# A change to a kernel

A Trainium2 kernel in Tile for eight cores. Each change is traced through the code before it is run; then its result is given, and at the end why.

## The inputs

From the reference program:

~~~python
D_MODEL = 1024
BATCH = 1
SEQ = 1024
DEPTH = 2
N_MIXERS = 2
HEAD_DIM_A = 64
DIL_GROUPS = ((128, 1), (512, 4), (2048, 16))
HEADS_PER_GROUP_A = 6
N_HEADS_A = HEADS_PER_GROUP_A * len(DIL_GROUPS)
WIDTH_A = N_HEADS_A * HEAD_DIM_A
N_BUCKETS = 32
T5_MAX_DISTANCE = 1024
N_HEADS_B = 16
QK_NOPE_DIM = 64
QK_ROPE_DIM = 32
V_HEAD_DIM = 64
Q_LORA_RANK = 256
KV_LORA_RANK = 128
WIDTH_B = N_HEADS_B * V_HEAD_DIM
IN_B = Q_LORA_RANK + KV_LORA_RANK + QK_ROPE_DIM + WIDTH_B
ROPE_THETA = 10000.0
Q_BLOCK = 128
DEPTH_A = (DEPTH + N_MIXERS - 1) // N_MIXERS
DEPTH_B = DEPTH // N_MIXERS
DEEPNORM_ALPHA = (2.0 * DEPTH) ** 0.25
DEEPNORM_BETA = (8.0 * DEPTH) ** -0.25
LN_EPS = 1e-5
RMS_EPS = 1e-6
NEG_INF = -1e30
kernel_name = "hybrid_dilated_mla_encoder"
_drawn_inputs = setup_float32
def setup_float32(seed: int = 0) -> dict:
    key = jax.random.key(0)
    ks = jax.random.split(key, 20)
    nrm = jax.random.normal
    D = D_MODEL
    x = nrm(ks[0], (BATCH, SEQ, D), jnp.float32)
    c = nrm(ks[1], (BATCH, D), jnp.float32)
    rel_bias = 0.2 * nrm(ks[2], (N_BUCKETS, N_HEADS_A), jnp.float32)
    ada_w = 0.5 * D ** -0.5 * nrm(ks[3], (DEPTH, D, 3 * D), jnp.float32)
    ada_b = 0.02 * nrm(ks[4], (DEPTH, 3 * D), jnp.float32)
    ln_g = 1.0 + 0.05 * nrm(ks[5], (DEPTH, D), jnp.float32)
    ln_b = 0.02 * nrm(ks[6], (DEPTH, D), jnp.float32)
    a_w_in = D ** -0.5 * nrm(ks[7], (DEPTH_A, D, 4 * WIDTH_A), jnp.float32)
    a_w_in = a_w_in.at[:, :, 2 * WIDTH_A:3 * WIDTH_A].multiply(DEEPNORM_BETA)
    a_w_out = DEEPNORM_BETA * WIDTH_A ** -0.5 * nrm(ks[8], (DEPTH_A, WIDTH_A, D), jnp.float32)
    b_w_in = D ** -0.5 * nrm(ks[9], (DEPTH_B, D, IN_B), jnp.float32)
    b_q_norm = 1.0 + 0.05 * nrm(ks[10], (DEPTH_B, Q_LORA_RANK), jnp.float32)
    b_w_uq = Q_LORA_RANK ** -0.5 * nrm(ks[11], (DEPTH_B, Q_LORA_RANK, N_HEADS_B * (QK_NOPE_DIM + QK_ROPE_DIM)), jnp.float32)
    b_kv_norm = 1.0 + 0.05 * nrm(ks[12], (DEPTH_B, KV_LORA_RANK), jnp.float32)
    b_w_ukv = KV_LORA_RANK ** -0.5 * nrm(ks[13], (DEPTH_B, KV_LORA_RANK, N_HEADS_B, QK_NOPE_DIM + V_HEAD_DIM), jnp.float32)
    b_w_ukv = b_w_ukv.at[..., QK_NOPE_DIM:].multiply(DEEPNORM_BETA).reshape(
        DEPTH_B, KV_LORA_RANK, N_HEADS_B * (QK_NOPE_DIM + V_HEAD_DIM))
    b_w_out = DEEPNORM_BETA * WIDTH_B ** -0.5 * nrm(ks[14], (DEPTH_B, WIDTH_B, D), jnp.float32)
    return {"x": x, "c": c, "rel_bias": rel_bias, "ada_w": ada_w, "ada_b": ada_b,
            "ln_g": ln_g, "ln_b": ln_b, "a_w_in": a_w_in, "a_w_out": a_w_out,
            "b_w_in": b_w_in, "b_q_norm": b_q_norm, "b_w_uq": b_w_uq, "b_kv_norm": b_kv_norm,
            "b_w_ukv": b_w_ukv, "b_w_out": b_w_out}
def setup_float32(seed=0):
    import zlib
    import numpy as np
    out = dict(_drawn_inputs(seed))
    spreads = {}
    factors = {'c': 4.708,
     'rel_bias': 8.0,
     'ada_w': 4.559,
     'ada_b': 8.0,
     'a_w_in': 8.0,
     'a_w_out': 8.0,
     'b_w_in': 5.026,
     'b_q_norm': 8.0,
     'b_w_uq': 8.0,
     'b_kv_norm': 8.0,
     'b_w_ukv': 3.494,
     'b_w_out': 5.159}
    for name, (base, spread) in spreads.items():
        noise = np.random.default_rng([zlib.crc32(name.encode()), seed]).standard_normal(out[name].shape)
        drawn = base * np.exp(spread * noise) if base else spread * noise
        out[name] = __import__('jax').numpy.asarray(drawn.astype(out[name].dtype))
    for name, factor in factors.items():
        out[name] = (out[name] * factor).astype(out[name].dtype)
    return out
def setup_inputs():
    return {k: jnp.asarray(v).astype(jnp.bfloat16) for k, v in setup_float32(0).items()}
~~~

## The kernel

This version passes the check below. Parts that the changes do not touch are left out, as marked.

~~~python
import math
import numpy as np
import ml_dtypes
from concourse import mybir
import concourse.bass as bass
ACT = mybir.ActivationFunctionType
ALU = mybir.AluOpType
AX = mybir.AxisListType
BF = mybir.dt.bfloat16
F32 = mybir.dt.float32
F16 = mybir.dt.float16
ALPHA = 4.0 ** 0.25
LN_EPS = 1e-5
RMS_EPS = 1e-6
YS = 2.0 ** -6
# ... lines 16 to 24 left out
    base = np.where(rel > 0, half, 0)
# ... lines 26 to 52 left out
def kernel(tc, ins, outs):
    nc = tc.nc
    out = outs[0]
    pid = nc.sync.partition_id()
    r = pid % 4
    a = pid // 4
    V, A, G, PE = nc.vector, nc.scalar, nc.gpsimd, nc.tensor
    oh_d = nc.inline_tensor(_onehots(), name="oh_c")
    rope_d = nc.inline_tensor(_rope(), name="rope_c")
    edge_d = nc.inline_tensor(_edge(), name="edge_c")
    idf_d = nc.inline_tensor(np.eye(128, dtype=np.float32), name="idf_c")
    flip_d = nc.inline_tensor(np.eye(128)[::-1].astype(ml_dtypes.bfloat16), name="flip_c")
    sel = np.zeros((6, 3, 128), np.float32)
# ... lines 66 to 71 stand in the diff
        pa = pa_cm.__enter__()
        def b1(shape, dt=F32, name="b1"):
            return ps.tile(shape, dt, name=name, tag="b1", bufs=4)
        def b2(shape, dt=F32, name="b2"):
            return ps.tile(shape, dt, name=name, tag="b2", bufs=2)
        flight = []
        def big(out, in_, window=3):
            d = nc.sync.dma_start(out=out, in_=in_)
            if len(flight) >= window:
                tc.add_manual_dep(d.ins, flight[-window].ins.name,
                                  mybir.DependencyInfo(mybir.DependencyClass.Sync, mybir.DependencyReason.DATA), reason="load window")
            flight.append(d)
# ... lines 84 to 92 left out
        idf = p.tile([128, 128], F32, name="idf")
# ... lines 94 to 98 left out
        flip = pa.tile([128, 128], BF, name="flip")
        nc.scalar.dma_start(out=flip[:], in_=flip_d[:, :])
        AXW = p.tile([128, 14848], BF, name="AXW", tag="AXW")
        aw = AXW[:, 0:6144].rearrange("p (l k f) -> p l k f", l=2, k=8)
        xr = AXW[:, 6144:10240].rearrange("p (t f) -> p t f", t=4)
        bf_ = AXW[:, 10240:14848].rearrange("p (s f) -> p s f", s=18)
# ... lines 105 to 108 left out
        x0 = ins["x"][0]
# ... lines 110 to 115 left out
        edge = pa.tile([128, 256], BF, name="edge")
        nc.scalar.dma_start(out=edge[:], in_=edge_d[bass.ds(nc.scalar.partition_id(), 1), :].to_broadcast([128, 256]))
        wv_ = ins["a_w_in"][0].rearrange("(k p) f -> p k f", p=128)
        w0 = [None] * 4
        wc = [None] * 4
        W1 = p.tile([128, 4, 8, 384], BF, name="W1", tag="W1")
        W2 = p.tile([128, 4, 8, 384], BF, name="W2", tag="W2")
        def ld_c(i):
            wc[i] = (W1 if i < 2 else W2)[:, 2 * (i % 2)]
            for h in range(2):
                big(wc[i][:, 4 * h:4 * h + 4], wv_[:, 4 * h:4 * h + 4, bass.ds(a * 384 + (1152 * i + 384), 384)])
        def ld_0(i):
            w0[i] = (W1 if i < 2 else W2)[:, 2 * (i % 2) + 1]
            for h in range(2):
                big(w0[i][:, 4 * h:4 * h + 4], wv_[:, 4 * h:4 * h + 4, 1152 * i:1152 * i + 384])
        idb = p.tile([128, 128], BF, name="idb")
# ... lines 132 to 137 stand in the diff
        A.activation(out=th[:], in_=cT[:], func=ACT.Tanh, scale=0.5)
        sc32 = pa.tile([128, 8], F32, name="sc32")
        V.scalar_tensor_tensor(out=sc32[:], in0=th[:], scalar=1.0, in1=cT[:], op0=ALU.add, op1=ALU.mult)
        sc2 = pa.tile([128, 8, 2], F16, name="sc2")
        V.tensor_scalar(out=sc2[:, :, 0], in0=sc32[:], scalar1=0.5, scalar2=None, op0=ALU.mult)
        V.scalar_tensor_tensor(out=sc2[:, :, 1], in0=sc32[:], scalar=0.5, in1=sc2[:, :, 0], op0=ALU.mult, op1=ALU.subtract)
# ... lines 144 to 146 left out
        V.tensor_copy(out=rT[:], in_=rT_ps[:])
        mods = []
        def modulation(l):
            mp = b1([128, 3, 2], name="mp")
            for j in range(3):
                for k in range(8):
                    PE.matmul(mp[:, j], aw[:, l, k, 128 * j:128 * j + 128], sc2[:, k], start=(k == 0), stop=(k == 7))
            mh = p.tile([128, 3], F32, name=f"mh{l}")
            V.tensor_tensor(out=mh[:], in0=mp[:, :, 0], in1=rT[:, 3 * l:3 * l + 3], op=ALU.add)
            mm = p.tile([128, 3], F32, name=f"mm{l}")
            V.tensor_tensor(out=mm[:], in0=mp[:, :, 1], in1=mh[:], op=ALU.add)
            M = p.tile([128, 8, 3], F32, name=f"M{l}")
            with tc.collective(replica_groups=GROUPS, shared_outs=[M[:]], sems=1) as cc:
                (rs,) = cc.sems
                inc = cc.remote_dma_broadcast_einops(M[:], mm[:], remote_sem=rs, repeat="R p f -> S p R f")
                cc.wait_inc(rs, inc, acquire=[M[:]])
            return M[:].rearrange("p r j -> p (r j)")
        vs = pa.tile([6, 2, 512], BF, name="vs")
        for g in range(2):
            vp = b1([6, 512], name="vp")
# ... lines 167 to 193 stand in the diff
            xt = b2([128, 4, 512], BF, name="xt")
            for kk in range(4):
# ... lines 196 to 216 stand in the diff
        def qk_project(wq, wk, qs, ks, nm):
            nq = qs.stop - qs.start
            hi, lo = [], []
            banks = [b1([128, 512], name="qk_ps") for _ in range(3)]
            for k in range(8):
                for c in range(3):
                    for (w, o0, sl, n) in ((wk, 0, ks, 256), (wq, 256, qs, nq)):
                        for part in (uh, ul):
                            PE.matmul(banks[c][:, o0:o0 + n], w[:, k, 128 * c:128 * c + 128], part[:, k, sl],
                                      start=(k == 0 and o0 == 0 and part is uh), stop=(k == 7 and part is ul),
                                      skip_group_check=True)
            for c in range(3):
                h = pa.tile([128, 256 + nq], F16, name=f"{nm}h{c}")
                l = pa.tile([128, 256 + nq], F16, name=f"{nm}l{c}")
                A.copy(out=h[:], in_=banks[c][:, 0:256 + nq])
                V.tensor_tensor(out=l[:], in0=banks[c][:, 0:256 + nq], in1=h[:], op=ALU.subtract)
                hi.append(h); lo.append(l)
            return hi, lo
        mx = p.tile([128, 18], F32, name="mx")
        nmx = p.tile([128, 18], F32, name="nmx")
        den = p.tile([128, 18], F32, name="den")
        PT = {}
        def scores(units):
# ... lines 240 to 247 left out
            for i, (slot, hh, bs, *_) in enumerate(units):
                Sb = pa.tile([128, 256], F32, name="Sb", tag="Sb", bufs=4)
                V.tensor_tensor_reduce(out=Sb[:], in0=S[:, hh, bs], in1=bias[:, slot], op0=ALU.add, op1=ALU.max,
                                       scale=1.0, scalar=-3e38, accum_out=mx[:, slot:slot + 1])
# ... lines 252 to 259 left out
        def v_project(w, sl, nm):
            vp = b1([128, 384], name="v_ps")
            for k in range(8):
                PE.matmul(vp[:], uh[:, k, sl], w[:, k], start=(k == 0), stop=(k == 7))
            h = pa.tile([128, 384], F16, name=nm + "h")
            l = pa.tile([128, 384], F16, name=nm + "l")
            A.copy(out=h[:], in_=vp[:])
            V.tensor_tensor(out=l[:], in0=vp[:], in1=h[:], op=ALU.subtract)
            return h, l
        def g_project(w, sl, nm):
            gp = b1([128, 384], name="g_ps")
            for k in range(8):
                PE.matmul(gp[:], uh[:, k, sl], w[:, k], start=(k == 0), stop=(k == 7))
            t = pa.tile([128, 384], F32, name="gth", tag="gth", bufs=2)
            A.activation(out=t[:], in_=gp[:], func=ACT.Tanh, scale=0.5)
# ... lines 275 to 323 stand in the diff
        with tc.collective(replica_groups=GROUPS, shared_outs=[st_r[:]], sems=1) as cc:
            (rs,) = cc.sems
# ... lines 326 to 334 stand in the diff
                n = 0
                for t in range(2):
                    for part in v[t]:
                        PE.matmul(op[:, j], PT[s][:, t], part[:, 64 * j:64 * j + 64], start=(n == 0), stop=(n == 3))
                        n += 1
            y = pa.tile([128, 384], F16, name=nm)
            for j, s in enumerate(slots):
                V.scalar_tensor_tensor(out=y[:, 64 * j:64 * j + 64], in0=op[:, j], scalar=rd[:, s:s + 1],
                                       in1=sg[:, 64 * j:64 * j + 64], op0=ALU.mult, op1=ALU.mult)
            return y
        ys = pa.tile([128, 8, 3, 32], F16, name="ys")
        for T in range(2):
            y = pv([6 + 6 * T + j for j in range(6)], vC, gC[T], f"yc{T}")
            yp = b1([128, 3, 128], F16, name="yp")
            for c in range(3):
                PE.transpose(yp[:, c], y[:, 128 * c:128 * c + 128], idh[:])
            A.copy(out=ys[:, 4 * T:4 * T + 4].rearrange("p S c i -> p c S i"), in_=yp[:].rearrange("p c (S i) -> p c S i", i=32))
        yr = p.tile([128, 8, 3, 32], F16, name="yr")
        with tc.collective(replica_groups=GROUPS, shared_outs=[yr[:]], sems=1) as cc:
            (rs,) = cc.sems
# ... lines 355 to 366 stand in the diff
        nm = pa.tile([6, 3, 128], F32, name="nm")
        dn = pa.tile([6, 3, 128], F32, name="dn")
        V.tensor_copy(out=nm[:, 0].rearrange("j (r i) -> j r i", r=4), in_=so_ps[:, 0].rearrange("j (i r) -> j r i", r=4))
        V.tensor_copy(out=dn[:, 0].rearrange("j (r i) -> j r i", r=4), in_=so_ps[:, 1].rearrange("j (i r) -> j r i", r=4))
        for s, d in ((0, nm), (1, dn)):
            G.tensor_copy(out=d[:, 1:3].rearrange("j g (r i) -> j (g r) i", r=4), in_=st_r[0:6, :, s])
        mn = pa.tile([6, 128], F32, name="mn")
# ... lines 374 to 396 stand in the diff
        PH = p.tile([128, 6, 1024], F32, name="PH", tag="W2")
        lnb = []
        for l in range(2):
            for nm in ("ln_g", "ln_b"):
# ... lines 401 to 414 stand in the diff
        V.tensor_tensor(out=Aa[:], in0=sc1b[:], in1=rT[:, 6:14], op=ALU.mult)
# ... lines 416 to 482 stand in the diff
            A.activation(out=junk[:, 0:n], in_=src, func=ACT.Square, accum_out=ss[:])
            rs_ = pb.tile([128, 1], F32, name="rs" + nm)
# ... lines 485 to 494 stand in the diff
        x1, x2 = kv[:, 128:144], kv[:, 144:160]
        V.tensor_tensor(out=t4[:, 0], in0=x1, in1=cs, op=ALU.mult)
        V.tensor_tensor(out=t4[:, 1], in0=x2, in1=sn, op=ALU.mult)
        V.tensor_tensor(out=t4[:, 2], in0=x2, in1=cs, op=ALU.mult)
        V.tensor_tensor(out=t4[:, 3], in0=x1, in1=sn, op=ALU.mult)
        kr32 = pb.tile([128, 32], F32, name="kr32")
        V.tensor_tensor(out=kr32[:, 0:16], in0=t4[:, 0], in1=t4[:, 1], op=ALU.subtract)
        V.tensor_tensor(out=kr32[:, 16:32], in0=t4[:, 2], in1=t4[:, 3], op=ALU.add)
        V.tensor_copy(out=kr[:, 0], in_=kr32[:])
        V.tensor_copy(out=kr[:, 1], in_=kr32[:])
        V.tensor_tensor(out=kr[:, 2], in0=kr32[:], in1=kr[:, 0], op=ALU.subtract)
        V.scalar_tensor_tensor(out=ag_s[:, 0], in0=kv[:, 0:128], scalar=rk[:], in1=gkb[:], op0=ALU.mult, op1=ALU.mult)
# ... lines 507 to 509 left out
        V.tensor_copy(out=ag_s[:, 1], in_=kT[:, 0])
        V.tensor_copy(out=ag_s[0:96, 2], in_=kT[0:96, 1])
        KV = pb.tile([128, 8, 3, 128], F16, name="KV")
        with tc.collective(replica_groups=GROUPS, shared_outs=[KV[:]], sems=1) as cc:
            (rs,) = cc.sems
# ... lines 515 to 524 stand in the diff
        cqT_ps = b1([128, 2, 2, 128], F16, name="cqT_ps")
        for s in range(2):
            for k in range(2):
                PE.transpose(cqT_ps[:, s, k], cq2[:, s, 128 * k:128 * k + 128], idh[:])
        cqT = pb.tile([128, 2, 2, 128], F16, name="cqT")
        V.tensor_copy(out=cqT[:], in_=cqT_ps[:])
# ... lines 531 to 550 left out
        for c4 in range(2):
# ... lines 552 to 558 left out
            for hh in range(2):
                dst = ql[:, 8 * c4:8 * c4 + 8].rearrange("p (c h) q -> p h c q", h=2)[:, hh]
                if hh:
                    A.activation(out=dst, in_=ql_ps[:, hh], func=ACT.Copy, scale=QS)
                else:
                    V.tensor_scalar(out=dst, in0=ql_ps[:, hh], scalar1=QS, scalar2=None, op0=ALU.mult)
# ... lines 565 to 581 stand in the diff
            qp = b1([96, 8, 128], F16, name="qp")
# ... lines 583 to 595 stand in the diff
        mB = pb.tile([128, 16], F32, name="mB")
        nB = pb.tile([128, 16], F32, name="nB")
        rB = pb.tile([128, 16], F32, name="rB")
        yb = pb.tile([128, 16, 64], F16, name="yb")
        ybT = pb.tile([128, 8, 128], F16, name="ybT")
        for g4 in range(4):
            PTg = p.tile([128, 8, 4, 128], F16, name="PTg", tag="U%d" % (g4 % 2))
            for hq in range(4):
# ... lines 604 to 612 left out
                A.activation(out=P[:].rearrange("p a b -> p (a b)"), in_=S[:].rearrange("p a b -> p (a b)"), func=ACT.Exp,
                             scale=SC, bias=nB[:, h:h + 1], accum_out=dB[:, h:h + 1])
# ... lines 615 to 621 left out
            ol = b1([128, 512], name="ol")
            for k in range(8):
                PE.matmul(ol[:], KV[:, k, 0], PTg[:, k].rearrange("p a b -> p (a b)"), start=(k == 0), stop=(k == 7))
            olT = pb.tile([128, 4, 128], F16, name="olT", tag="olT", bufs=2)
# ... lines 626 to 632 stand in the diff
            for hq in range(4):
                h = 4 * g4 + hq
                V.scalar_tensor_tensor(out=yb[:, h], in0=ov[:, hq], scalar=rB[:, h:h + 1], in1=sgb[:, 64 * h:64 * h + 64],
                                       op0=ALU.mult, op1=ALU.mult)
            yp2 = b1([128, 2, 128], F16, name="yp2")
# ... lines 638 to 648 stand in the diff
            inc = cc.remote_dma_broadcast_einops(fg[:], fo[:], remote_sem=rs, repeat="R p f -> S p R f")
            cc.wait_inc(rs, inc, acquire=[fg[:]])
        ov_ = out[0].rearrange("(R i r) c -> r i R c", R=8, r=4)
        for q in range(4):
            nc.sync.dma_start(out=ov_[q], in_=fg[32 * q:32 * q + 32])
        pb_cm.__exit__(None, None, None)
~~~

## The check

Each version is built for the chip and then run in the instruction-level simulator with its race detector on. The run must end, and the outputs must be finite and agree with the reference within bounds. A version can fail by a data race, a semaphore race, a deadlock, NaN or inf, wrong values, a read of memory that it has not written, or a refusal by the build. The simulator fills memory that was never written with NaN and refuses most reads of bytes that still belong to an earlier tile. Tile gives a tile its slot at its first write; tiles of one tag take their slots in the order in which the code first writes them, while other ready work may be reordered; a deadlock over slots is found when the kernel is built.

## Change 1, to the kernel above

~~~diff
--- before.py
+++ after.py
@@ -66,6 +66,10 @@
     for j in range(6):
         sel[j, j // 2, 64 * (j % 2):64 * (j % 2) + 64] = 1.0
     sel_d = nc.inline_tensor(sel.astype(np.float16), name="sel_c")
+    abs_ = np.zeros((4, 2, 128), np.float32)
+    abs_[0:2, 0] = 1.0
+    abs_[2:4, 1] = 1.0
+    abs_d = nc.inline_tensor(abs_, name="abs_c")
     vec_d = nc.dram_tensor("vec_d", [2, 6, 512], BF)
     with tc.sbuf_pool(name="sb", bufs=1) as p, tc.psum_pool(name="ps", bufs=1) as ps:
         pa_cm = tc.sbuf_pool(name="pa", bufs=1)
@@ -132,6 +136,12 @@
         V.tensor_copy(out=idb[:], in_=idf[:])
         idh = p.tile([128, 128], F16, name="idh")
         V.tensor_copy(out=idh[:], in_=idf[:])
+        ones = p.tile([128, 1], F32, name="ones")
+        G.memset(ones[:], 1.0)
+        ab_sel = p.tile([4, 2, 128], F32, name="ab_sel")
+        nc.scalar.dma_start(out=ab_sel[:], in_=abs_d[:, :, :])
+        st_s = pa.tile([128, 8, 2, 32], F32, name="st_s")
+        V.memset(st_s[:], 0.0)
         mhalf = p.tile([128, 1], F32, name="mhalf")
         G.memset(mhalf[:], -0.5)
         th = pa.tile([128, 8], F32, name="th")
@@ -167,27 +177,24 @@
             PE.matmul(vp[:], tb[:, g], ohs[:, g], start=True, stop=True)
             V.tensor_scalar(out=vs[:, g], in0=vp[:], scalar1=8.0, scalar2=-1e30, op0=ALU.mult, op1=ALU.max)
         nc.scalar.dma_start(out=vec_d[:, :, :].rearrange("g j i -> j g i"), in_=vs[:])
-        ld_c(0); ld_c(1)
-        for g, base, sl in ((0, 64, 0), (1, 128, 6), (1, 0, 12)):
+        ld_c(0); ld_c(1); ld_0(1); ld_0(0)
+        for n_, (g, base, sl) in enumerate(((1, 128, 6), (1, 0, 12), (0, 64, 0))):
             src = bass.AP(vec_d, g * 6 * 512 + base, [[1, 128], [512, 6], [1, 256]])
-            nc.scalar.dma_start(out=bf_[:, sl:sl + 6], in_=src)
-        ld_0(1); ld_0(0); ld_c(2); ld_0(2); ld_c(3); ld_0(3)
+            d = nc.scalar.dma_start(out=bf_[:, sl:sl + 6], in_=src)
+            tc.add_manual_dep(d.ins, flight[n_ + 1].ins.name,
+                              mybir.DependencyInfo(mybir.DependencyClass.Sync, mybir.DependencyReason.DATA), reason="load window")
+        ld_c(2); ld_c(3); ld_0(2); ld_0(3)
         big(aw[:, 1], adv[1])
         rope = p.tile([128, 64], F32, name="rope")
         nc.sync.dma_start(out=rope[:], in_=rope_d[bass.ds(pid, 1)].rearrange("o p f -> (o p) f"))
         selt = p.tile([6, 3, 128], F16, name="selt")
         nc.sync.dma_start(out=selt[:], in_=sel_d[:, :, :])
-        xres = p.tile([128, 1024], BF, name="xres")
-        xo = x0[bass.ds(pid * 128, 128), :].rearrange("(i r) c -> r i c", r=4)
-        for q in range(4):
-            nc.sync.dma_start(out=xres[32 * q:32 * q + 32], in_=xo[q])
         wo = p.tile([128, 9, 1024], BF, name="wo", tag="wo")
         wov = ins["a_w_out"][0].rearrange("(k p) f -> p k f", p=128)
         for h in range(3):
             big(wo[:, 3 * h:3 * h + 3], wov[:, 3 * h:3 * h + 3])
-        M0 = modulation(0)
-        sc1 = p.tile([128, 8], F32, name="sc1")
-        V.tensor_scalar(out=sc1[:], in0=M0[:, 8:16], scalar1=1.0, scalar2=None, op0=ALU.add)
+        xTo = p.tile([128, 8, 128], BF, name="xTo")
+        xts = []
         uh = p.tile([128, 8, 512], F16, name="uh", tag="U0")
         ul = p.tile([128, 8, 512], F16, name="ul", tag="U1")
         for k4 in range(2):
@@ -196,21 +203,20 @@
                 k = 4 * k4 + kk
                 for t in range(4):
                     PE.transpose(xt[:, kk, 128 * t:128 * t + 128], xr[:, t, 128 * k:128 * k + 128], idb[:])
+            V.tensor_copy(out=xTo[:, 4 * k4:4 * k4 + 4].rearrange("p k (r i) -> p k r i", r=4),
+                          in_=xt[:, :, 320:448].rearrange("p k (i r) -> p k r i", r=4))
+            xts.append(xt)
+        M0 = modulation(0)
+        sc1 = p.tile([128, 8], F32, name="sc1")
+        V.tensor_scalar(out=sc1[:], in0=M0[:, 8:16], scalar1=1.0, scalar2=None, op0=ALU.add)
+        for k4 in range(2):
+            xt = xts[k4]
             for kk in range(4):
                 k = 4 * k4 + kk
                 u32 = pa.tile([128, 512], F32, name="u32", tag="u32", bufs=3)
                 A.activation(out=u32[:], in_=xt[:, kk], func=ACT.Identity, scale=sc1[:, k:k + 1], bias=M0[:, k:k + 1])
                 V.tensor_copy(out=uh[:, k], in_=u32[:])
                 (V if k % 3 else G).tensor_tensor(out=ul[:, k], in0=u32[:], in1=uh[:, k], op=ALU.subtract)
-        bias = pa.tile([128, 18, 256], BF, name="bias")
-        for s in range(0, 18, 2):
-            bp = b1([128, 512], name="bp")
-            PE.matmul(bp[:], flip[:], bf_[:, s:s + 2].rearrange("p a b -> p (a b)"), start=True, stop=True)
-            if s < 6:
-                V.tensor_tensor(out=bias[:, s:s + 2], in0=bp[:].rearrange("p (a b) -> p a b", a=2),
-                                in1=edge[:].rearrange("p (o b) -> p o b", o=1).to_broadcast([128, 2, 256]), op=ALU.add)
-            else:
-                V.tensor_copy(out=bias[:, s:s + 2], in_=bp[:].rearrange("p (a b) -> p a b", a=2))
         C = slice(0, 256)
         E_ = slice(256, 512)
         O_ = slice(320, 448)
@@ -275,49 +281,32 @@
             sg = pa.tile([128, 384], F32, name=nm)
             V.scalar_tensor_tensor(out=sg[:], in0=t[:], scalar=1.0, in1=gp[:], op0=ALU.add, op1=ALU.mult)
             return sg
-        ch, cl = qk_project(wc[0], wc[1], C, C, "c")
-        oh_, ol_ = qk_project(w0[0], w0[1], O_, E_, "o")
-        K_ = slice(0, 256)
+        bias = pa.tile([128, 18, 256], BF, name="bias")
+        def make_bias():
+            for s in (6, 12, 8, 14, 10, 16, 0, 2, 4):
+                bp = b1([128, 512], name="bp")
+                PE.matmul(bp[:], flip[:], bf_[:, s:s + 2].rearrange("p a b -> p (a b)"), start=True, stop=True)
+                if s < 6:
+                    V.tensor_tensor(out=bias[:, s:s + 2], in0=bp[:].rearrange("p (a b) -> p a b", a=2),
+                                    in1=edge[:].rearrange("p (o b) -> p o b", o=1).to_broadcast([128, 2, 256]), op=ALU.add)
+                else:
+                    V.tensor_copy(out=bias[:, s:s + 2], in_=bp[:].rearrange("p (a b) -> p a b", a=2))
         def cls(c):
             scores([(6 + 6 * T + 2 * c + hh, hh, T, ch[c][:, K_], cl[c][:, K_],
                      ch[c][:, 256 + 128 * T:384 + 128 * T], cl[c][:, 256 + 128 * T:384 + 128 * T])
                     for T in range(2) for hh in range(2)])
-        own = [(2 * c + hh, hh, c % 2, oh_[c][:, K_], ol_[c][:, K_], oh_[c][:, 256:384], ol_[c][:, 256:384])
-               for c in range(3) for hh in range(2)]
+        K_ = slice(0, 256)
+        ch, cl = qk_project(wc[0], wc[1], C, C, "c")
+        make_bias()
         cls(0)
-        M1 = modulation(1)
-        vC = [v_project(wc[2], slice(128 * t, 128 * t + 128), f"vc{t}") for t in range(2)]
+        oh_, ol_ = qk_project(w0[0], w0[1], O_, E_, "o")
         cls(1)
         cls(2)
-        vO = [v_project(w0[2], slice(256 + 128 * t, 384 + 128 * t), f"vo{t}") for t in range(2)]
-        scores(own[0:4])
-        scores(own[4:6])
-        gC = [g_project(wc[3], slice(128 * t, 128 * t + 128), f"gc{t}") for t in range(2)]
-        gO = g_project(w0[3], O_, "go")
-        bwi = p.tile([128, 8, 1440], BF, name="bwi", tag="AXW")
-        bwv = ins["b_w_in"][0].rearrange("(k p) f -> p k f", p=128)
-        big(bwi[:, :, 0:416], bwv[:, :, 0:416])
-        WB = p.tile([128, 12288], BF, name="WB", tag="W1")
-        uq = WB[:, 8192:11264].rearrange("p (k h e) -> p k h e", k=2, h=16)
-        bwo = WB[:, 0:8192].rearrange("p (k f) -> p k f", k=8)
-        big(uq, ins["b_w_uq"][0].rearrange("(k p) (h e) -> p k h e", p=128, e=96))
-        ukv = p.tile([128, 16, 128], BF, name="ukv")
-        big(ukv[:], ins["b_w_ukv"][0].rearrange("p (h e) -> p h e", e=128))
-        gqb = p.tile([128, 256], BF, name="gqb")
-        nc.sync.dma_start(out=gqb[:], in_=ins["b_q_norm"][0:1, :].to_broadcast([128, 256]))
-        gkb = p.tile([128, 128], BF, name="gkb")
-        nc.sync.dma_start(out=gkb[:], in_=ins["b_kv_norm"][0:1, :].to_broadcast([128, 128]))
-        for h in range(4):
-            big(bwi[:, 2 * h:2 * h + 2, 416:1440], bwv[:, 2 * h:2 * h + 2, 416:1440])
-        bov = ins["b_w_out"][0].rearrange("(k p) f -> p k f", p=128)
-        for h in range(4):
-            big(bwo[:, 2 * h:2 * h + 2], bov[:, 2 * h:2 * h + 2])
+        M1 = modulation(1)
         st_ps = b1([6, 2, 2, 128], name="st_ps")
         for T in range(2):
             PE.transpose(st_ps[:, 0, T], nmx[:, 6 + 6 * T:12 + 6 * T], idf[:])
             PE.transpose(st_ps[:, 1, T], den[:, 6 + 6 * T:12 + 6 * T], idf[:])
-        st_s = pa.tile([128, 8, 2, 32], F32, name="st_s")
-        V.memset(st_s[:], 0.0)
         for s in range(2):
             V.tensor_copy(out=st_s[0:6, :, s], in_=st_ps[:, s].rearrange("j T (S i) -> j (T S) i", i=32))
         st_r = p.tile([128, 8, 2, 32], F32, name="st_r")
@@ -326,9 +315,15 @@
             inc = cc.remote_dma_broadcast_einops(st_r[:].rearrange("p r s i -> p r (s i)"), st_s[:].rearrange("p r s i -> p r (s i)"),
                                                  remote_sem=rs, rearrange="R p S f -> S p R f")
             cc.wait_inc(rs, inc, acquire=[st_r[:]])
+        own = [(2 * c + hh, hh, c % 2, oh_[c][:, K_], ol_[c][:, K_], oh_[c][:, 256:384], ol_[c][:, 256:384])
+               for c in range(3) for hh in range(2)]
+        vC = [v_project(wc[2], slice(128 * t, 128 * t + 128), f"vc{t}") for t in range(2)]
+        scores(own[0:4])
+        scores(own[4:6])
+        gC = [g_project(wc[3], slice(128 * t, 128 * t + 128), f"gc{t}") for t in range(2)]
         rd = p.tile([128, 18], F32, name="rd")
-        V.reciprocal(rd[:], den[:])
-        V.tensor_scalar(out=rd[:], in0=rd[:], scalar1=0.5 * YS, scalar2=None, op0=ALU.mult)
+        V.reciprocal(rd[:, 6:18], den[:, 6:18])
+        V.tensor_scalar(out=rd[:, 6:18], in0=rd[:, 6:18], scalar1=0.5 * YS, scalar2=None, op0=ALU.mult)
         def pv(slots, v, sg, nm):
             op = b1([128, 6, 64], name="o_ps")
             for j, s in enumerate(slots):
@@ -355,12 +350,6 @@
             inc = cc.remote_dma_broadcast_einops(yr[:].rearrange("p r c i -> p r (c i)"), ys[:].rearrange("p r c i -> p r (c i)"),
                                                  remote_sem=rs, rearrange="R p S f -> S p R f")
             cc.wait_inc(rs, inc, acquire=[yr[:]])
-        y = pv(list(range(6)), vO, gO, "yo")
-        yop = b1([128, 3, 128], F16, name="yp")
-        for c in range(3):
-            PE.transpose(yop[:, c], y[:, 128 * c:128 * c + 128], idh[:])
-        yoT = p.tile([128, 3, 4, 32], F16, name="yoT")
-        A.copy(out=yoT[:], in_=yop[:].rearrange("p c (i r) -> p c r i", r=4))
         so_ps = b1([6, 2, 128], name="so_ps")
         PE.transpose(so_ps[:, 0], nmx[:, 0:6], idf[:])
         PE.transpose(so_ps[:, 1], den[:, 0:6], idf[:])
@@ -374,23 +363,55 @@
         V.tensor_tensor(out=mn[:], in0=nm[:, 0], in1=nm[:, 1], op=ALU.min)
         V.tensor_tensor(out=mn[:], in0=mn[:], in1=nm[:, 2], op=ALU.min)
         df = pa.tile([6, 3, 128], F32, name="df")
-        V.tensor_tensor(out=df[:], in0=mn[:].rearrange("j (o i) -> j o i", o=1).to_broadcast([6, 3, 128]), in1=nm[:], op=ALU.subtract)
+        G.tensor_tensor(out=df[:], in0=mn[:].rearrange("j (o i) -> j o i", o=1).to_broadcast([6, 3, 128]), in1=nm[:], op=ALU.subtract)
         ex = pa.tile([6, 3, 128], F32, name="ex")
         A.activation(out=ex[:], in_=df[:], func=ACT.Exp)
-        V.tensor_tensor(out=ex[:], in0=ex[:], in1=dn[:], op=ALU.mult)
+        G.tensor_tensor(out=ex[:], in0=ex[:], in1=dn[:], op=ALU.mult)
         sm = pa.tile([6, 128], F32, name="sm")
-        V.tensor_tensor(out=sm[:], in0=ex[:, 0], in1=ex[:, 1], op=ALU.add)
-        V.tensor_tensor(out=sm[:], in0=sm[:], in1=ex[:, 2], op=ALU.add)
+        G.tensor_tensor(out=sm[:], in0=ex[:, 0], in1=ex[:, 1], op=ALU.add)
+        G.tensor_tensor(out=sm[:], in0=sm[:], in1=ex[:, 2], op=ALU.add)
         V.reciprocal(sm[:], sm[:])
         wt = pa.tile([6, 3, 128], F16, name="wt")
-        V.tensor_tensor(out=wt[:], in0=ex[:], in1=sm[:].rearrange("j (o i) -> j o i", o=1).to_broadcast([6, 3, 128]), op=ALU.mult)
-        yw = p.tile([128, 3, 3, 128], F16, name="yw")
+        G.tensor_tensor(out=wt[:], in0=ex[:], in1=sm[:].rearrange("j (o i) -> j o i", o=1).to_broadcast([6, 3, 128]), op=ALU.mult)
+        vO = [v_project(w0[2], slice(256 + 128 * t, 384 + 128 * t), f"vo{t}") for t in range(2)]
+        gO = g_project(w0[3], O_, "go")
+        V.reciprocal(rd[:, 0:6], den[:, 0:6])
+        V.tensor_scalar(out=rd[:, 0:6], in0=rd[:, 0:6], scalar1=0.5 * YS, scalar2=None, op0=ALU.mult)
+        y = pv(list(range(6)), vO, gO, "yo")
+        yop = b1([128, 3, 128], F16, name="yp")
+        for c in range(3):
+            PE.transpose(yop[:, c], y[:, 128 * c:128 * c + 128], idh[:])
+        yoT = p.tile([128, 3, 4, 32], F16, name="yoT")
+        A.copy(out=yoT[:], in_=yop[:].rearrange("p c (i r) -> p c r i", r=4))
+        bwi = p.tile([128, 8, 1440], BF, name="bwi", tag="AXW")
+        bwv = ins["b_w_in"][0].rearrange("(k p) f -> p k f", p=128)
+        big(bwi[:, :, 0:416], bwv[:, :, 0:416])
+        WB = p.tile([128, 12288], BF, name="WB", tag="W1")
+        uq = WB[:, 8192:11264].rearrange("p (k h e) -> p k h e", k=2, h=16)
+        bwo = WB[:, 0:8192].rearrange("p (k f) -> p k f", k=8)
+        big(uq, ins["b_w_uq"][0].rearrange("(k p) (h e) -> p k h e", p=128, e=96))
+        ukv = p.tile([128, 16, 128], BF, name="ukv")
+        big(ukv[:], ins["b_w_ukv"][0].rearrange("p (h e) -> p h e", e=128))
+        gqb = p.tile([128, 256], BF, name="gqb")
+        nc.sync.dma_start(out=gqb[:], in_=ins["b_q_norm"][0:1, :].to_broadcast([128, 256]))
+        gkb = p.tile([128, 128], BF, name="gkb")
+        nc.sync.dma_start(out=gkb[:], in_=ins["b_kv_norm"][0:1, :].to_broadcast([128, 128]))
+        for h in range(4):
+            big(bwi[:, 2 * h:2 * h + 2, 416:1440], bwv[:, 2 * h:2 * h + 2, 416:1440])
+        bov = ins["b_w_out"][0].rearrange("(k p) f -> p k f", p=128)
+        for h in range(4):
+            big(bwo[:, 2 * h:2 * h + 2], bov[:, 2 * h:2 * h + 2])
+        ywO = p.tile([128, 3, 128], F16, name="ywO")
+        ywC = p.tile([128, 3, 2, 128], F16, name="ywC")
+        wbs = []
         for c in range(3):
             wb = b1([128, 3, 128], name="wb")
             PE.matmul(wb[:].rearrange("p g i -> p (g i)"), selt[:, c], wt[:].rearrange("j g i -> j (g i)"), start=True, stop=True)
-            V.tensor_tensor(out=yw[:, c, 0], in0=wb[:, 0], in1=yoT[:, c].rearrange("p r i -> p (r i)"), op=ALU.mult)
-            V.tensor_tensor(out=yw[:, c, 1:3].rearrange("p g (r i) -> p (g r) i", i=32),
-                            in0=wb[:, 1:3].rearrange("p g (r i) -> p (g r) i", i=32), in1=yr[:, :, c], op=ALU.mult)
+            wbs.append(wb)
+            V.tensor_tensor(out=ywO[:, c], in0=wb[:, 0], in1=yoT[:, c].rearrange("p r i -> p (r i)"), op=ALU.mult)
+        for c in range(3):
+            V.tensor_tensor(out=ywC[:, c].rearrange("p g (r i) -> p (g r) i", i=32),
+                            in0=wbs[c][:, 1:3].rearrange("p g (r i) -> p (g r) i", i=32), in1=yr[:, :, c], op=ALU.mult)
         pa_cm.__exit__(None, None, None)
         pb_cm = tc.sbuf_pool(name="pb", bufs=1, reuse_waits="tile")
         pb = pb_cm.__enter__()
@@ -401,14 +422,8 @@
                 t = pb.tile([128, 1024], BF, name=f"{nm}{l}")
                 nc.sync.dma_start(out=t[:], in_=ins[nm][l:l + 1, :].to_broadcast([128, 1024]))
                 lnb.append(t)
-        def gate_rows(M, name, scale):
-            g_ps = b2([128, 1024], name="g_ps2")
-            for k in range(8):
-                PE.transpose(g_ps[:, 128 * k:128 * k + 128], M[:, 16 + k:17 + k].to_broadcast([128, 128]), idf[:])
-            g = PH[:, int(name[1])]
-            A.activation(out=g, in_=g_ps[:], func=ACT.Copy, scale=scale)
-            return g
-        g0 = gate_rows(M0, "g0", 1.0 / YS)
+        g0c = pb.tile([128, 8], F32, name="g0c")
+        V.tensor_scalar(out=g0c[:], in0=M0[:, 16:24], scalar1=1.0 / (YS * ALPHA), scalar2=None, op0=ALU.mult)
         sc1b = pb.tile([128, 8], F32, name="sc1b")
         V.tensor_scalar(out=sc1b[:], in0=M1[:, 8:16], scalar1=1.0, scalar2=None, op0=ALU.add)
         Aa = pb.tile([128, 8], F32, name="Aa")
@@ -416,67 +431,80 @@
         Ab = pb.tile([128, 8], F32, name="Ab")
         V.tensor_tensor(out=Ab[:], in0=sc1b[:], in1=rT[:, 14:22], op=ALU.mult)
         V.tensor_tensor(out=Ab[:], in0=Ab[:], in1=M1[:, 0:8], op=ALU.add)
-        g1 = gate_rows(M1, "g1", 1.0)
+        AB = pb.tile([128, 8, 4], F16, name="AB")
+        for i, t in ((0, Aa), (2, Ab)):
+            V.tensor_copy(out=AB[:, :, i], in_=t[:])
+            V.tensor_tensor(out=AB[:, :, i + 1], in0=t[:], in1=AB[:, :, i], op=ALU.subtract)
+        ab_l = pb.tile([4, 416], F32, name="ab_l")
+        ab_g = pb.tile([4, 1024], F16, name="ab_g")
+        for c0, n, dst in ((0, 416, ab_l[:]), (416, 512, ab_g[:, 0:512]), (928, 512, ab_g[:, 512:1024])):
+            t = b1([4, n], name="ab_ps")
+            for k in range(8):
+                PE.matmul(t[:], AB[:, k], bwi[:, k, c0:c0 + n], start=(k == 0), stop=(k == 7))
+            A.copy(out=dst, in_=t[:])
+        ABr = pb.tile([128, 2, 416], F32, name="ABr")
+        for i in range(2):
+            t = b1([128, 416], name="abr_ps")
+            PE.matmul(t[:], ab_sel[:, i], ab_l[:], start=True, stop=True)
+            A.copy(out=ABr[:, i], in_=t[:])
         ukT = pb.tile([128, 8, 128], BF, name="ukT")
         uk_ps = b1([128, 8, 128], BF, name="uk_ps")
-        ukn = pb.tile([128, 16, 64], BF, name="ukn")
+        ukn = pb.tile([128, 16, 64], BF, name="ukn", tag="ukn")
         G.tensor_copy(out=ukn[:], in_=ukv[:, :, 0:64])
         uqn = pb.tile([128, 2, 16, 64], BF, name="uqn")
         G.tensor_copy(out=uqn[:], in_=uq[:, :, :, 0:64])
         for c in range(8):
             PE.transpose(uk_ps[:, c], ukn[:, 2 * c:2 * c + 2].rearrange("p a b -> p (a b)"), idb[:])
         V.tensor_copy(out=ukT[:], in_=uk_ps[:])
-        xa = PH[:, 2]
-        G.tensor_scalar(out=xa, in0=xres[:], scalar1=ALPHA, scalar2=None, op0=ALU.mult)
-        def out_ln(lhs, w, nk, g, xa_, nm):
-            z_ps = b2([128, 1024], name="z_ps")
-            for h in range(2):
-                for k in range(nk):
-                    PE.matmul(z_ps[:, 512 * h:512 * h + 512], lhs(k), w[:, k, 512 * h:512 * h + 512], start=(k == 0), stop=(k == nk - 1))
-            z = PH[:, 3]
-            bs = pb.tile([128, 2, 6], F32, name="bs" + nm)
-            for h in range(2):
-                hs = slice(512 * h, 512 * h + 512)
-                V.tensor_tensor(out=z[:, hs], in0=z_ps[:, hs], in1=g[:, hs], op=ALU.mult)
-                V.tensor_tensor(out=z[:, hs], in0=z[:, hs], in1=xa_[:, hs], op=ALU.add)
-                V.bn_stats(out=bs[:, h], in_=z[:, hs])
-            mv = pb.tile([128, 2], F32, name="mv" + nm)
-            V.bn_aggr(out=mv[:], in_=bs[:].rearrange("p a b -> p (a b)"))
+        zp = b2([128, 8, 128], name="zp")
+        for c in range(8):
+            for k in range(3):
+                PE.matmul(zp[:, c], wo[:, k, 128 * c:128 * c + 128], ywO[:, k], start=(k == 0 and c % 4 == 0), stop=False, skip_group_check=True)
+        z = PH[:, 0].rearrange("p (k i) -> p k i", k=8)
+        zh = pb.tile([128, 8, 128], F16, name="zh")
+        zl = pb.tile([128, 8, 128], F16, name="zl", tag="zl")
+        stp = b1([128, 2], name="stp")
+        kvq = b1([128, 416], name="kvq")
+        def fin(c):
+            PE.matmul(stp[:, 0:1], z[:, c], ones[:], start=(c == 0), stop=(c == 7), skip_group_check=True)
+            PE.matmul(stp[:, 1:2], zsq[c][:], ones[:], start=False, stop=(c == 7), skip_group_check=True)
+            PE.matmul(kvq[:], zh[:, c], bwi[:, c, 0:416], start=(c == 0), stop=False)
+            PE.matmul(kvq[:], zl[:, c], bwi[:, c, 0:416], start=False, stop=(c == 7))
+        zsq = []
+        for c in range(8):
+            for g in range(2):
+                for k in range(3):
+                    PE.matmul(zp[:, c], wo[:, 3 + 3 * g + k, 128 * c:128 * c + 128], ywC[:, k, g], start=False,
+                              stop=(g == 1 and k == 2 and c % 4 == 3), skip_group_check=True)
+            V.scalar_tensor_tensor(out=z[:, c], in0=zp[:, c], scalar=g0c[:, c:c + 1], in1=xTo[:, c], op0=ALU.mult, op1=ALU.add)
+            za = pb.tile([128, 128], F32, name="za", tag="za", bufs=3)
+            V.tensor_scalar(out=za[:], in0=z[:, c], scalar1=Aa[:, c:c + 1], scalar2=None, op0=ALU.mult)
+            A.copy(out=zh[:, c], in_=za[:])
+            V.tensor_tensor(out=zl[:, c], in0=za[:], in1=zh[:, c], op=ALU.subtract)
+            q = pb.tile([128, 128], F32, name="zsq", tag="zsq", bufs=3)
+            A.activation(out=q[:], in_=z[:, c], func=ACT.Square)
+            zsq.append(q)
+            if c:
+                fin(c - 1)
+        fin(7)
+        def moments(st, n, eps, nm):
+            mv = pb.tile([128, 4], F32, name="mv" + nm)
+            V.tensor_scalar(out=mv[:, 0:2], in0=st, scalar1=1.0 / n, scalar2=None, op0=ALU.mult)
+            V.scalar_tensor_tensor(out=mv[:, 2:3], in0=mv[:, 0:1], scalar=mv[:, 0:1], in1=mv[:, 1:2], op0=ALU.mult, op1=ALU.subtract)
+            V.tensor_scalar(out=mv[:, 3:4], in0=mv[:, 2:3], scalar1=-1.0, scalar2=eps, op0=ALU.mult, op1=ALU.add)
             rstd = pb.tile([128, 1], F32, name="rstd" + nm)
-            V.tensor_scalar(out=rstd[:], in0=mv[:, 1:2], scalar1=LN_EPS, scalar2=None, op0=ALU.add)
-            G.tensor_tensor(out=rstd[:], in0=rstd[:], in1=mhalf[:], op=ALU.pow)
-            return z, mv, rstd
-        kt_of = [(0, 0), (0, 1), (0, 2), (1, 0), (1, 1), (1, 2), (2, 0), (2, 1), (2, 2)]
-        z, mv, rstd = out_ln(lambda k: yw[:, kt_of[k][1], kt_of[k][0]], wo, 9, g0, xa, "0")
-        xh = PH[:, 4]
-        V.tensor_scalar(out=xh, in0=z, scalar1=mv[:, 0:1], scalar2=rstd[:], op0=ALU.subtract, op1=ALU.mult)
-        xhp = b2([128, 8, 128], name="xhp")
-        for k in range(8):
-            PE.transpose(xhp[:, k], xh[:, 128 * k:128 * k + 128], idf[:])
-        u1 = PH[:, 5].rearrange("p (k i) -> p k i", k=8)
-        u1h = pb.tile([128, 8, 128], F16, name="u1h")
-        u1l = pb.tile([128, 8, 128], F16, name="u1l")
-        for k in range(8):
-            if k % 2:
-                A.activation(out=u1[:, k], in_=xhp[:, k], func=ACT.Identity, scale=Aa[:, k:k + 1], bias=Ab[:, k:k + 1])
-            else:
-                V.tensor_scalar(out=u1[:, k], in0=xhp[:, k], scalar1=Aa[:, k:k + 1], scalar2=Ab[:, k:k + 1], op0=ALU.mult, op1=ALU.add)
-            if k % 4 == 3:
-                ks = slice(k - 3, k + 1)
-                A.copy(out=u1h[:, ks], in_=u1[:, ks])
-                V.tensor_tensor(out=u1l[:, ks], in0=u1[:, ks], in1=u1h[:, ks], op=ALU.subtract)
-        xb = pb.tile([128, 1024], F32, name="xb")
-        G.tensor_tensor(out=xb[:], in0=xh, in1=lnb[0][:], op=ALU.mult)
-        G.tensor_tensor(out=xb[:], in0=xb[:], in1=lnb[1][:], op=ALU.add)
-        G.tensor_scalar(out=xb[:], in0=xb[:], scalar1=ALPHA, scalar2=None, op0=ALU.mult)
-        def proj_b(c0, n):
-            t = b1([128, n], name="pb")
-            i = 0
-            for k in range(8):
-                for part in (u1h, u1l):
-                    PE.matmul(t[:], part[:, k], bwi[:, k, c0:c0 + n], start=(i == 0), stop=(i == 15))
-                    i += 1
-            return t
+            G.tensor_tensor(out=rstd[:], in0=mv[:, 3:4], in1=mhalf[:], op=ALU.pow)
+            nmu = pb.tile([128, 1], F32, name="nmu" + nm)
+            V.tensor_scalar(out=nmu[:], in0=mv[:, 0:1], scalar1=-1.0, scalar2=None, op0=ALU.mult)
+            return nmu, mv[:, 3:4], rstd
+        nmu0, ve0, rstd0 = moments(stp[:], 1024, LN_EPS / ALPHA ** 2, "0")
+        lat = pb.tile([128, 416], F32, name="lat")
+        lt = pb.tile([128, 416], F32, name="lt")
+        kc, qc = slice(256, 416), slice(0, 256)
+        for s_ in (kc, qc):
+            V.scalar_tensor_tensor(out=lt[:, s_], in0=ABr[:, 0, s_], scalar=nmu0[:], in1=kvq[:, s_], op0=ALU.mult, op1=ALU.add)
+        for s_ in (kc, qc):
+            V.scalar_tensor_tensor(out=lat[:, s_], in0=lt[:, s_], scalar=rstd0[:], in1=ABr[:, 1, s_], op0=ALU.mult, op1=ALU.add)
         def rms(src, n, nm):
             junk = pb.tile([128, 256], F32, name="junk", tag="junk", bufs=2)
             ss = pb.tile([128, 1], F32, name="ss" + nm)
@@ -485,10 +513,11 @@
             V.tensor_scalar(out=rs_[:], in0=ss[:], scalar1=1.0 / n, scalar2=RMS_EPS, op0=ALU.mult, op1=ALU.add)
             G.tensor_tensor(out=rs_[:], in0=rs_[:], in1=mhalf[:], op=ALU.pow)
             return rs_
-        kv = proj_b(256, 160)
+        kv = lat[:, 256:416]
         ag_s = pb.tile([128, 3, 128], F16, name="ag_s")
-        V.memset(ag_s[96:128, 2], 0.0)
+        G.memset(ag_s[96:128, 2], 0.0)
         rk = rms(kv[:, 0:128], 128, "k")
+        rq = rms(lat[:, 0:256], 256, "q")
         kr = pb.tile([128, 3, 32], F16, name="kr")
         cs, sn = rope[:, 0:16], rope[:, 16:32]
         t4 = pb.tile([128, 4, 16], F32, name="t4")
@@ -515,10 +544,8 @@
             inc = cc.remote_dma_broadcast_einops(KV[:].rearrange("p r a i -> p r (a i)"), ag_s[:].rearrange("p a i -> p (a i)"),
                                                  remote_sem=rs, repeat="R p f -> S p R f")
             cc.wait_inc(rs, inc, acquire=[KV[:]])
-        cq = proj_b(0, 256)
-        rq = rms(cq[:], 256, "q")
         cqn = pb.tile([128, 256], F32, name="cqn")
-        V.scalar_tensor_tensor(out=cqn[:], in0=cq[:], scalar=rq[:], in1=gqb[:], op0=ALU.mult, op1=ALU.mult)
+        V.scalar_tensor_tensor(out=cqn[:], in0=lat[:, 0:256], scalar=rq[:], in1=gqb[:], op0=ALU.mult, op1=ALU.mult)
         cq2 = pb.tile([128, 2, 256], F16, name="cq2")
         A.copy(out=cq2[:, 0], in_=cqn[:])
         V.tensor_tensor(out=cq2[:, 1], in0=cqn[:], in1=cq2[:, 0], op=ALU.subtract)
@@ -565,17 +592,17 @@
         qr = pb.tile([128, 16, 3, 32], F16, name="qr")
         csb = rope[:, 32:48].rearrange("p (o f) -> p o f", o=1).to_broadcast([128, 16, 16])
         snb = rope[:, 48:64].rearrange("p (o f) -> p o f", o=1).to_broadcast([128, 16, 16])
-        tq = pb.tile([128, 4, 16, 16], F32, name="tq")
+        tq = PH[:, 4].rearrange("p (a h f) -> p a h f", a=4, h=16)
         q1, q2 = qr_ps[:, :, 0:16], qr_ps[:, :, 16:32]
         V.tensor_tensor(out=tq[:, 0], in0=q1, in1=csb, op=ALU.mult)
         V.tensor_tensor(out=tq[:, 1], in0=q2, in1=snb, op=ALU.mult)
         V.tensor_tensor(out=tq[:, 2], in0=q2, in1=csb, op=ALU.mult)
         V.tensor_tensor(out=tq[:, 3], in0=q1, in1=snb, op=ALU.mult)
-        qr32 = pb.tile([128, 16, 32], F32, name="qr32")
+        qr32 = PH[:, 5, 0:512].rearrange("p (h f) -> p h f", h=16)
         G.tensor_tensor(out=qr32[:, :, 0:16], in0=tq[:, 0], in1=tq[:, 1], op=ALU.subtract)
         G.tensor_tensor(out=qr32[:, :, 16:32], in0=tq[:, 2], in1=tq[:, 3], op=ALU.add)
-        A.copy(out=qr[:, :, 0], in_=qr32[:])
-        V.tensor_tensor(out=qr[:, :, 1], in0=qr32[:], in1=qr[:, :, 0], op=ALU.subtract)
+        A.copy(out=qr[:, :, 0], in_=qr32)
+        V.tensor_tensor(out=qr[:, :, 1], in0=qr32, in1=qr[:, :, 0], op=ALU.subtract)
         G.tensor_copy(out=qr[:, :, 2], in_=qr[:, :, 0])
         qrT = pb.tile([96, 16, 128], F16, name="qrT")
         for h8 in range(2):
@@ -583,13 +610,40 @@
             for h in range(8):
                 PE.transpose(qp[:, h], qr[:, 8 * h8 + h].rearrange("p a b -> p (a b)"), idh[:])
             (V.tensor_copy if h8 else A.copy)(out=qrT[:, 8 * h8:8 * h8 + 8], in_=qp[:])
-        sgb = pb.tile([128, 1024], F32, name="sgb")
+        zr = b2([128, 1024], name="zr")
+        for k in range(8):
+            PE.transpose(zr[:, 128 * k:128 * k + 128], z[:, k], idf[:])
+        nms = pb.tile([128, 1], F32, name="nms")
+        V.tensor_tensor(out=nms[:], in0=nmu0[:], in1=rstd0[:], op=ALU.mult)
+        xn = PH[:, 1]
+        A.activation(out=xn, in_=zr[:], func=ACT.Identity, scale=rstd0[:], bias=nms[:])
+        G.tensor_tensor(out=xn, in0=xn, in1=lnb[0][:], op=ALU.mult)
+        x1 = pb.tile([128, 1024], F16, name="x1")
+        G.tensor_tensor(out=x1[:], in0=xn, in1=lnb[1][:], op=ALU.add)
+        g_ps = b2([128, 1024], name="g_ps2")
+        for k in range(8):
+            PE.transpose(g_ps[:, 128 * k:128 * k + 128], M1[:, 16 + k:17 + k].to_broadcast([128, 128]), idf[:])
+        g1 = PH[:, 2]
+        A.activation(out=g1, in_=g_ps[:], func=ACT.Copy, scale=1.0 / ALPHA)
+        for k in range(8):
+            G.tensor_tensor(out=bwo[:, k], in0=bwo[:, k], in1=g1, op=ALU.mult)
+        cor = pb.tile([128, 4], F32, name="cor")
+        V.tensor_copy(out=cor[:, 0:2], in_=nmu0[:].to_broadcast([128, 2]))
+        V.tensor_tensor(out=cor[:, 2:4], in0=ve0.to_broadcast([128, 2]), in1=rstd0[:].to_broadcast([128, 2]), op=ALU.mult)
+        corT_ps = b1([4, 128], name="corT_ps")
+        PE.transpose(corT_ps[:], cor[:], idf[:])
+        corT = pb.tile([4, 128], F16, name="corT")
+        V.tensor_copy(out=corT[:], in_=corT_ps[:])
+        hr = pb.tile([128, 1], F32, name="hr")
+        V.tensor_scalar(out=hr[:], in0=rstd0[:], scalar1=0.5, scalar2=None, op0=ALU.mult)
+        sgb = PH[:, 3]
         for h in range(2):
             gp = b1([128, 512], name="gp")
             for k in range(8):
-                PE.matmul(gp[:], u1h[:, k], bwi[:, k, 416 + 512 * h:928 + 512 * h], start=(k == 0), stop=(k == 7))
+                PE.matmul(gp[:], zh[:, k], bwi[:, k, 416 + 512 * h:928 + 512 * h], start=(k == 0), stop=False)
+            PE.matmul(gp[:], corT[:], ab_g[:, 512 * h:512 * h + 512], start=False, stop=True)
             t = pb.tile([128, 512], F32, name="gtb", tag="gtb", bufs=2)
-            A.activation(out=t[:], in_=gp[:], func=ACT.Tanh, scale=0.5)
+            A.activation(out=t[:], in_=gp[:], func=ACT.Tanh, scale=hr[:])
             V.scalar_tensor_tensor(out=sgb[:, 512 * h:512 * h + 512], in0=t[:], scalar=1.0, in1=gp[:], op0=ALU.add, op1=ALU.mult)
         SC = 1.0 / (QS * math.sqrt(96.0))
         dB = pb.tile([128, 16], F32, name="dB")
@@ -626,7 +680,7 @@
             A.copy(out=olT[:].rearrange("p a b -> p (a b)"), in_=ol[:])
             hs = slice(4 * g4, 4 * g4 + 4)
             V.reciprocal(rB[:, hs], dB[:, hs])
-            V.tensor_scalar(out=rB[:, hs], in0=rB[:, hs], scalar1=0.5, scalar2=None, op0=ALU.mult)
+            V.tensor_scalar(out=rB[:, hs], in0=rB[:, hs], scalar1=hr[:], scalar2=None, op0=ALU.mult)
             ov = b1([128, 4, 64], name="ov")
             for hq in range(4):
                 PE.matmul(ov[:, hq], olT[:, hq], ukv[:, 4 * g4 + hq, 64:128], start=True, stop=True)
@@ -638,11 +692,32 @@
             for c in range(2):
                 PE.transpose(yp2[:, c], yb[:, 4 * g4 + 2 * c:4 * g4 + 2 * c + 2].rearrange("p a b -> p (a b)"), idh[:])
             A.copy(out=ybT[:, 2 * g4:2 * g4 + 2], in_=yp2[:])
-        z, mv, rstd = out_ln(lambda k: ybT[:, k], bwo, 8, g1, xb, "1")
-        V.tensor_scalar(out=z, in0=z, scalar1=mv[:, 0:1], scalar2=rstd[:], op0=ALU.subtract, op1=ALU.mult)
-        V.tensor_tensor(out=z, in0=z, in1=lnb[2][:], op=ALU.mult)
-        fo = pb.tile([128, 1024], BF, name="fo")
-        V.tensor_tensor(out=fo[:], in0=z, in1=lnb[3][:], op=ALU.add)
+        z_ps = b2([128, 1024], name="z_ps")
+        fo = pb.tile([128, 1024], BF, name="fo", tag="ukn")
+        fx = pb.tile([128, 1024], F16, name="fx", tag="zl")
+        bs = pb.tile([128, 2, 6], F32, name="bs")
+        for h in range(2):
+            hs = slice(512 * h, 512 * h + 512)
+            PE.matmul(z_ps[:, hs], idh[:], x1[:, hs], start=True, stop=False)
+            for k in range(8):
+                PE.matmul(z_ps[:, hs], ybT[:, k], bwo[:, k, hs], start=False, stop=(k == 7))
+            V.bn_stats(out=bs[:, h], in_=z_ps[:, hs])
+        mv = pb.tile([128, 2], F32, name="mv1")
+        V.bn_aggr(out=mv[:], in_=bs[:].rearrange("p a b -> p (a b)"))
+        ve = pb.tile([128, 1], F32, name="ve")
+        V.tensor_scalar(out=ve[:], in0=mv[:, 1:2], scalar1=LN_EPS / ALPHA ** 2, scalar2=None, op0=ALU.add)
+        rs1 = pb.tile([128, 1], F32, name="rs1")
+        G.tensor_tensor(out=rs1[:], in0=ve[:], in1=mhalf[:], op=ALU.pow)
+        nm1 = pb.tile([128, 1], F32, name="nm1")
+        V.scalar_tensor_tensor(out=nm1[:], in0=mv[:, 0:1], scalar=-1.0, in1=rs1[:], op0=ALU.mult, op1=ALU.mult)
+        for h in range(2):
+            hs = slice(512 * h, 512 * h + 512)
+            if h:
+                A.activation(out=fx[:, hs], in_=z_ps[:, hs], func=ACT.Identity, scale=rs1[:], bias=nm1[:])
+            else:
+                V.tensor_scalar(out=fx[:, hs], in0=z_ps[:, hs], scalar1=rs1[:], scalar2=nm1[:], op0=ALU.mult, op1=ALU.add)
+            V.tensor_tensor(out=fx[:, hs], in0=fx[:, hs], in1=lnb[2][:, hs], op=ALU.mult)
+            V.tensor_tensor(out=fo[:, hs], in0=fx[:, hs], in1=lnb[3][:, hs], op=ALU.add)
         fg = p.tile([128, 8, 1024], BF, name="fg", tag="wo")
         with tc.collective(replica_groups=GROUPS, shared_outs=[fg[:]], sems=1) as cc:
             (rs,) = cc.sems
~~~

### Trace

1. The diff in order.
- Adds `abs_`/`abs_d`, `ones`, `ab_sel` [4,2,128]; `st_s` and its memset move up; `vec_d` loads get waits on `flight[n_ + 1]`; the weight loads are reordered.
- `xres` goes; `xTo` is copied from `xt`; both `xt` tiles (tag b2) are held over `modulation(0)`.
- `bias` moves into `make_bias`; projections, `modulation(1)` and the statistics exchange are reordered; `rd` is done in two parts; the `AXW`/`W1` reloads move after `yoT`.
- The combine goes to GpSimd; `yw` becomes `ywO`, `ywC`.
- LN 0 is rebuilt in transposed form: `g0c`, `AB`, `ab_l`, `ab_g`, `ABr`, `zp`, `z`, `zh`, `zl`, `stp`, `kvq`, `moments`, `lat`.
- `tq`, `qr32`, `sgb` move into `PH`; `x1`, a scaled `bwo`, `corT`, `hr`, and a new final LN with `fo` on tag "ukn" and `fx` on tag "zl".

2. Do the held `xt` tiles jam tag b2? Each is 4*512*2 = 4096 bytes, and b2 has two buffers. `modulation` takes only `mp` from b1. The two `xt` are read by the eight `A.activation(out=u32...)` calls and then become free, before any printed later b2 tile. No cycle shows there.

3. Is every load that feeds `bf_` ordered? `vec_d` is written from `vs`, then read by three DMAs through `bass.AP(vec_d, ...)`. Their waits name `flight` entries 1, 2 and 3, which exist after `ld_c(0); ld_c(1); ld_0(1); ld_0(0)`, since each appends two. They come on top of Tile's own tracking of `vec_d`. `make_bias` covers s = 6, 12, 8, 14, 10, 16, 0, 2, 4: nine pairs, all 18 slots, called before `cls(0)`. Nothing in `bias` is left unwritten.

4. Tag reuse. `bwi` on AXW follows the last users `aw` (`modulation(1)`), `xr` and `bf_`. `WB` on W1 follows the projections from `wc[0..1]`, `w0[0..1]`. `PH` on W2 follows `vO` and `gO`, which are now written earlier than `PH`. `PH` is 6*1024*4 = 24576 bytes, equal to W2's 4*8*384*2 = 24576. `fo` is 2048 bytes like `ukn`, `fx` 2048 like `zl`. These all fit.

5. b1 slots (four). `qk_project` holds three banks and frees them by the copies. `wbs` holds three, and `wb` for c = 0..2 is read by `ywO`, then `ywC`. In LN 0, `stp` and `kvq` are held over the loop while `zp` is a b2 tile. `uk_ps`, `ab_ps`, `abr_ps` end earlier. No order of first writes waits on a later one.

6. PSUM bits. `zp` has channels 0..3 in one bank, 4..7 in the next; `start=(k == 0 and c % 4 == 0)` clears each bank once, and c = 1..3 find clear bits and overwrite, then accumulate, as the Trainium skill states for one `first_mm` per bank × quadrant. In `stp`, column 0 starts at c = 0 and column 1 follows with `start=False`: it overwrites at c = 0, then adds. VectorE reads `zp[:, c]` while TensorE has later channels of that bank to write; Tile serialises same-bank pairs of two engines.

7. Operand legality. The GpSimd operands `df`, `ex`, `dn`, `sm`, `wt`, `xn`, `bwo` are all SBUF. `zp`, `stp`, `kvq` are read by VectorE with one PSUM operand each. The fp32 matmuls pair `z` or `zsq` with `ones`, and `ab_sel` with `ab_l`. `zh` (fp16) with `bwi` (bf16) is the same pairing as `uh` with `w`. Closed.

8. Algebra. LN 0 is (z − mu)·rstd with z = x + gate·y/ALPHA, and eps divided by ALPHA². `stp` gives the sum and sum of squares; `mv[:,2]` is mean² − E2, and `mv[:,3]` is var + eps. `kvq` = Σ Aa·z·w; subtracting mu·ABr[0], multiplying by rstd and adding ABr[1] matches the former affine form. The identity holds in real numbers. What differs is that the fp16 split now takes `za`, before normalisation: `A.copy(out=zh[:, c], in_=za[:])`. Formerly `u1h` came from `xh`, already scaled by rstd. Does Aa·z fit in fp16, whose largest finite value is 65504?

9. Magnitudes from the inputs. c has std 4.708, so silu(c) has rms about 3.2. `ada_w` has std 0.5·4.559/32 = 0.071. Over 1024 terms M has std 0.071·32·3.2 ≈ 7.3 for shift, scale and gate. u = x·(1+scale)+shift has rms about 10. `a_w_in` has std 8/32 = 0.25, so the gate is about 0.25·32·10 ≈ 82, and v, with factor 0.5, about 41. The scores are in the thousands, so softmax and group weights are close to one-hot and attention output stays near 41. silu(gate) has rms about 58, and y about 2400. `y` is stored times YS, about 37, which fits.

10. `a_w_out` has std 0.5·8/√1152 ≈ 0.118. With about 384 live terms of 1152 the projection is 0.118·19.6·2400 ≈ 5500. `g0c` = gate/(YS·ALPHA) removes YS again, so z has rms about 5500·7.3/1.414 ≈ 28000. `Aa` = (1+scale1)·ln_g has rms about 7.3. `za` then has rms about 200000, three times the fp16 maximum. Even allowing a factor of ten in the estimate, the product of three Gaussian-like factors over 128·1024 elements per core has tails beyond 65504.

11. Consequence. The fp32 `za` holds 2e5; `zh` rounds it to inf. `zl` = za − inf = −inf. Then `PE.matmul(kvq[:], zh...)` and `PE.matmul(kvq[:], zl...)` add inf·w and −inf·w: NaN in `kvq`, hence in `lat`, `ag_s` and the exchange. The Trainium skill does not say that the conversion saturates; a clamp would leave finite, wrong latents instead.

12. Is there a scale elsewhere that closes this? `zp` comes from `ywO`/`ywC`, with YS inside; `g0c` divides by YS; `xTo` is raw x; no rstd appears before `zh`. Lines 144-146, which set up `rT`, are left out, but `rT[:, 6:14]` was used for Aa on normalised data before, so it carries no 1/std. `corT` also puts √var, some 3e4, into fp16, close to the limit.

13. Weighing. Slots, tags, PSUM bits and ordering close. The fp16 split of unnormalised `za` overflows on every schedule, since it depends on the data only. Forecast: inf in `zh`, NaN in `kvq`, before any comparison of values; a saturating cast would turn this into wrong values.

Verdict before the run: it produces NaN or inf (chance of passing: 10 in 100).

### Result

The version produced NaN or inf.

~~~text
concourse.bass_interp.WorkerFailure: Worker process crashed during simulation: 1 (exit code 1), 2 (exit code 1), 3 (exit code 1), 4 (exit code 1), 5 (exit code 1), 6 (exit code 1), 7 (exit code 1), 8 (exit code 1)
Worker 1 raised bass_rust.NonfiniteError: zh_1178 has 7662 nonfinite elements, 46.76513671875%
(The other workers' errors are in this exception's `raised`, and on stderr.)
~~~

## Trying a fix

Steps 9 to 11 found this: `A.copy(out=zh[:, c], in_=za[:])` overflows fp16. The message's 7662 elements at 46.765 % make a 128 by 128 slice of `zh`. Scaling all of `z` by one power of two, eps by its square, also covers `corT` from step 12.

~~~diff
--- before.py
+++ after.py
@@ -14,4 +14,5 @@
 RMS_EPS = 1e-6
 YS = 2.0 ** -6
+ZS = 2.0 ** -10
 QS = 1.0 / 16.0
 NEG = -1e30
@@ -207,4 +208,5 @@
                           in_=xt[:, :, 320:448].rearrange("p k (i r) -> p k r i", r=4))
             xts.append(xt)
+        V.tensor_scalar(out=xTo[:], in0=xTo[:], scalar1=ZS, scalar2=None, op0=ALU.mult)
         M0 = modulation(0)
         sc1 = p.tile([128, 8], F32, name="sc1")
@@ -424,5 +426,5 @@
                 lnb.append(t)
         g0c = pb.tile([128, 8], F32, name="g0c")
-        V.tensor_scalar(out=g0c[:], in0=M0[:, 16:24], scalar1=1.0 / (YS * ALPHA), scalar2=None, op0=ALU.mult)
+        V.tensor_scalar(out=g0c[:], in0=M0[:, 16:24], scalar1=ZS / (YS * ALPHA), scalar2=None, op0=ALU.mult)
         sc1b = pb.tile([128, 8], F32, name="sc1b")
         V.tensor_scalar(out=sc1b[:], in0=M1[:, 8:16], scalar1=1.0, scalar2=None, op0=ALU.add)
@@ -498,5 +500,5 @@
             V.tensor_scalar(out=nmu[:], in0=mv[:, 0:1], scalar1=-1.0, scalar2=None, op0=ALU.mult)
             return nmu, mv[:, 3:4], rstd
-        nmu0, ve0, rstd0 = moments(stp[:], 1024, LN_EPS / ALPHA ** 2, "0")
+        nmu0, ve0, rstd0 = moments(stp[:], 1024, LN_EPS * ZS ** 2 / ALPHA ** 2, "0")
         lat = pb.tile([128, 416], F32, name="lat")
         lt = pb.tile([128, 416], F32, name="lt")
~~~

Both terms of `z` shrink by 2^-10, so `za` near 2e5 becomes about 200 and leaves a factor of 300 for tails. `nmu0`, `ve0` and `rstd0` follow, so `lat`, `xn` and the gate through `hr` keep their values. No tile is added. The remaining risks are larger tails, and rounding in the scaled bf16 `bwo` or the fp16 final norm, which the first fault hid. Chance of passing: 76 in 100.

The patched version passed the check.

The patched version passed, so in the simulator the scaled split stays finite and its values agree within the bounds. It was not run on a chip. The patch cures the fault and keeps the whole change, at the price of one more VectorE pass over `xTo`. Scaling `za` alone, with `kvq` and the gate corrected, would be another place, but it was not run, and the `corT` entries would need care of their own. The eps hunk and the effect on `corT` were not tested alone.

## Why change 1 failed

The rule comes from the format: an fp16 tile holds nothing finite above 65504. Before the change `u1h` came from `xh`, already multiplied by `rstd`; that protected the F16 split.

A chip would be harmed too: nearly half of those elements do not fit the format, in whatever order the instructions run. An inf makes `zl` -inf and `kvq` NaN; should the cast clamp, `zh` alone still feeds the gate with clipped values.

The trace in hindsight. The forecast was right, by the real cause. Steps 8 to 11 decided it: fp16 split before normalisation, then magnitudes.

The estimates recount: 0.118·19.6·2400 ≈ 5550, and 28000·7.3 ≈ 204000, about 3.1 times 65504. Nearly half of one slice being nonfinite agrees with that size.

Step 12 rested partly on left-out lines for `rT`, and step 2 on the printed b2 tiles only. The result settles the doubt about saturation for the simulator: the cast gave nonfinite values. Whether `corT` would have overflowed at the unscaled size was not run; in the patched version its entries are scaled down with `z`.

To carry over. When a change moves a conversion to fp16, as in a hi/lo split, from a normalisation's output to values not yet normalised, estimate their magnitude from the input factors and compare it with 65504.
